# A change to a kernel

A Trainium2 kernel in raw Bass. Each change is traced through the code before it is run; then its result is given, and at the end why.

## The inputs

From the reference program:

~~~python
D_MODEL = 1024
BATCH = 1
SEQ = 512
DEPTH = 2
N_MIXERS = 2
N_NSA_LAYERS = (DEPTH + 1) // 2
N_RG_LAYERS = DEPTH // 2
EPS = 1e-6
NSA_HEADS = 16
NSA_GROUPS = 4
NSA_HPG = NSA_HEADS // NSA_GROUPS
HEAD_DIM = 64
CMP_STRIDE = 16
CMP_BLOCK = 2 * CMP_STRIDE
CMP_HIDDEN = 256
SEL_BLOCK = 64
SEL_TOP_N = 8
WINDOW = 512
Q_BLOCK = 128
N_BRANCH = 3
Q_DIM = NSA_HEADS * HEAD_DIM
KV_DIM = NSA_GROUPS * HEAD_DIM
NSA_IN = Q_DIM + 6 * KV_DIM + N_BRANCH * NSA_HEADS
RNN_WIDTH = 1408
RNN_BLOCKS = 16
RNN_BLOCK_W = RNN_WIDTH // RNN_BLOCKS
CONV_WIDTH = 4
RG_C = 8.0
FFN_HIDDEN = ((8 * D_MODEL // 3 + 255) // 256) * 256
N_ATTN_LAYERS = (DEPTH + 1) // 2
N_RWKV_LAYERS = DEPTH // 2
DA_HEADS = 8
DA_HEAD_DIM = D_MODEL // (2 * DA_HEADS)
DA_QBLOCK = 128
RMS_EPS = 1e-5
RW_HEAD = 64
RW_HEADS = D_MODEL // RW_HEAD
RW_DECAY_LORA = max(32, int(round(1.8 * D_MODEL ** 0.5 / 32)) * 32)
RW_AAA_LORA = max(32, int(round(1.8 * D_MODEL ** 0.5 / 32)) * 32)
RW_GN_EPS = 64e-5
def setup_inputs(seed=0):
    out = dict(first_inputs(seed))
    for name, value in second_inputs(seed + 1).items():
        if name != "x":
            out[name + "_2"] = value
    return out
def setup_inputs(seed=0):
    import zlib
    import numpy as np
    out = dict(_drawn_inputs(seed))
    spreads = {}
    factors = {'nsa_cmp_pos': 3.14,
     'nsa_q_gain': 5.862,
     'nsa_k_gain': 5.378,
     'rg_b_a': 8.0,
     'rg_b_x': 8.0,
     'attn_subln_g_2': 6.655,
     'rw_w1_2': 8.0,
     'rw_w2_2': 8.0,
     'rw_a0_2': 5.053,
     'rw_k_k_2': 7.627,
     'rw_k_a_2': 5.778,
     'rw_lnx_g_2': 21.73,
     'rw_lnx_b_2': 25.229,
     'moe_rg_b_2': 4.776,
     'moe_re_b_2': 6.945}
    for name, (base, spread) in spreads.items():
        noise = np.random.default_rng([zlib.crc32(name.encode()), seed]).standard_normal(out[name].shape)
        drawn = base * np.exp(spread * noise) if base else spread * noise
        out[name] = __import__('jax').numpy.asarray(drawn.astype(out[name].dtype))
    for name, factor in factors.items():
        out[name] = (out[name] * factor).astype(out[name].dtype)
    return out
~~~

## The kernel

This version passes the check below. Parts that the changes do not touch are left out, as marked.

~~~python
import math
from contextlib import ExitStack
import concourse.bass as bass
from concourse import mybir
F32 = mybir.dt.float32
F32R = mybir.dt.float32r
BF16 = mybir.dt.bfloat16
I32 = mybir.dt.int32
U32 = mybir.dt.uint32
P = 128
SEQ = 512
D = 1024
KD = D // P
TC = SEQ // P
HD = 64
# ... lines 16 to 27 left out
    def __init__(self, eng, sem):
        self.eng, self.sem, self.n, self.base = eng, sem, 0, None
    def link(self, ins):
        self.n += 1
        ins.then_inc(self.sem, 1)
        self.eng.wait_ge(self.sem, self.n if self.base is None else self.base + self.n)
        return ins
# ... lines 35 to 62 left out
class EarlyWeights:
    def __init__(self, B, name, st, kt, cols, loads, tile=None):
        self.w = st.enter_context(B.nc.sbuf_tensor(name + "_w0", [P, kt, cols], F32)) if tile is None else tile
        self.loaded = B.sem(name + "_w0_loaded")
        self.loads = loads(self.w, 0)
    def load(self, sp):
        for dst, src in self.loads:
            sp.dma_start(dst, src).then_inc(self.loaded, 16)
def dense(B, name, n, tiles, kt, kp, width, loads, x, act_body=None, dve_body=None, unrolled=False, xhi=None, xlo=None, is_split=False, pool_body=None, dve_head=None, norm=None, early=None, sp_tail=None, slots=None):
    nc, ACT, ALU = B.nc, B.ACT, B.ALU
    with ExitStack() as st:
# ... lines 74 to 82 left out
        ps = st.enter_context(nc.psum_tensor(name + "_ps", [P, 2 * tiles, SEQ], F32))
# ... lines 84 to 111 left out
        def _(pe):
            def products(i, slot, r):
# ... lines 114 to 121 left out
                for o, k in order:
                    cols = slice(o * width, (o + 1) * width)
# ... lines 124 to 129 left out
                    last = nc.tensor.matmul(ps[0:width, slot * tiles + o], wlo[:, slot, k, cols], xhi[:, k], start=False, stop=(k == kt - 1))
# ... lines 131 to 136 stand in the diff
            def take(i, slot):
                act.wait_ge(products_done, i + 1)
                act_body(i, slot, banks(slot)).then_inc(act_done, 1)
            def body(i, slot, r):
                if not first(i):
                    act.wait_ge(products_done, i - 1)
                if is_first(i):
                    src = early.w if early else slots[0]
                    act.wait_ge(early.loaded if early else w_loaded[0], 16 * n_dma)
                    nc.scalar.activation(whi[:, 0, halves[0]], src[:, halves[0]], ACT.Copy).then_inc(hi_half, 1)
                    nc.scalar.activation(whi[:, 0, halves[1]], src[:, halves[1]], ACT.Copy).then_inc(hi_done, 1)
                else:
                    act.wait_ge(w_loaded[slot], (r + 1 - (slot == 0 and early is not None)) * 16 * n_dma)
                    nc.scalar.activation(whi[:, slot], slots[slot], ACT.Copy).then_inc(hi_done, 1)
                if act_body and not (isinstance(i, int) and i == 0):
                    take(i - 1, 1 - slot)
# ... lines 153 to 165 stand in the diff
            if act_body:
                take(n - 1, (n - 1) % 2)
        @block.vector
        def _(dve):
# ... lines 170 to 172 left out
            def body(i, slot, r):
                if is_first(i):
                    src = early.w if early else slots[0]
                    dve.wait_ge(hi_half, 1)
                    nc.vector.tensor_tensor(wlo[:, 0, halves[0]], src[:, halves[0]], whi[:, 0, halves[0]].bitcast(F32), ALU.subtract).then_inc(lo_half, 1)
                    dve.wait_ge(hi_done, 1)
                    nc.vector.tensor_tensor(wlo[:, 0, halves[1]], src[:, halves[1]], whi[:, 0, halves[1]].bitcast(F32), ALU.subtract).then_inc(lo_done, 1)
# ... lines 180 to 183 left out
                    take(i - 1, 1 - slot)
# ... lines 185 to 199 stand in the diff
                            norm.scale(dve, k)
                        if k:
                            dve.wait_ge(x_hi_done, k)
                            norm.remainder(k - 1, xlo[:, k - 1], xhi[:, k - 1]).then_inc(x_split, 1)
# ... lines 204 to 209 stand in the diff
        self.summed_early = summed_early
# ... lines 211 to 232 stand in the diff
        return B.nc.scalar.activation(xhi, self.t[:, k], B.ACT.Identity, bias=B.modT[:, self.layer, self.part, k:k + 1])
    def coefficients(self, dve):
        B, ALU = self.B, self.B.ALU
        B.nc.vector.scalar_tensor_tensor(out=self.coef[:], in0=B.modT[:, self.layer, self.part + 1], scalar=1.0,
# ... lines 237 to 249 stand in the diff
        return B.nc.vector.scalar_tensor_tensor(out=xlo, in0=self.t[:, k], scalar=B.modT[:, self.layer, self.part, k:k + 1],
                                                in1=xhi.bitcast(F32), op0=ALU.add, op1=ALU.subtract)
def constants(B, norm, early):
    nc, A = B.nc, B.A
    ACT, ALU = B.ACT, B.ALU
    with ExitStack() as st:
        ps = st.enter_context(nc.psum_tensor("c_ps", [P, 7, 512], F32))
        xrow = st.enter_context(nc.sbuf_tensor("c_xrow", [P, TC, D], F32))
# ... lines 258 to 263 left out
        psM, psR = ps[:, 6], ps[:, 0]
        x_loaded, v_loaded = B.sem("x_loaded"), B.sem("v_loaded")
        B.cmp_mask = st.enter_context(nc.sbuf_tensor("c_cmp_mask", [P, TC, 32], F32))
        B.router_loaded = nc.alloc_semaphore("router_loaded")
        B.y_dram = nc.dram_tensor("expert_rows", (ROOM * BLK, D), F32, kind="Internal").ap()
        pool_chain, turned, taken, masks_zero = B.sem("c_pool_chain"), B.sem("c_turned"), B.sem("c_taken"), B.sem("c_masks_zero")
        block = st.enter_context(nc.Block())
        B.vec = {}
        dmas = []
        for tile, rows in enumerate(B.vector_rows):
# ... lines 274 to 357 left out
        def _(pe):
# ... lines 359 to 369 left out
            for tile in range(NV):
                last = nc.tensor.transpose(ps[:, 4 + tile // 4, (tile % 4) * P:(tile % 4 + 1) * P], vrow[:, tile, :], B.ident[:])
# ... lines 372 to 374 left out
            for k in range(KD):
                pe.wait_ge(m_loaded[k], 16)
                for t in range(4):
                    last = nc.tensor.matmul(psM[t * 32:(t + 1) * 32], B.cond[:, k:k + 1].broadcast_to([P, 32]), modw[:, k, t * 512:(t + 1) * 512],
                                            start=(k == 0), stop=(k == KD - 1))
# ... lines 380 to 385 stand in the diff
                last = nc.tensor.transpose(psR[:, j * P:(j + 1) * P], modrow[:, j * P:(j + 1) * P], B.ident[:])
            last.then_inc(m_turned, 1)
def add_mixed(B, layer, part, tiles=2):
    nc, ALU = B.nc, B.ALU
    def body(dve, i, slot, ps):
        for o in range(tiles):
            x = B.xT[:, bass.ds(i * tiles + o, 1)]
# ... lines 393 to 395 left out
def ffn(B, layer):
# ... lines 397 to 400 left out
    with ExitStack() as st:
        with ExitStack() as s2:
            normed = s2.enter_context(nc.sbuf_tensor(f"ffn{layer}_normed", [P, KD, SEQ], F32))
            rstd = s2.enter_context(nc.sbuf_tensor(f"ffn{layer}_rstd", [P, SEQ], F32))
# ... lines 405 to 409 left out
        with ExitStack() as s2:
            xhi = s2.enter_context(nc.sbuf_tensor(f"ffn{layer}_xhi", [P, KD, SEQ], F32R))
            xlo = s2.enter_context(nc.sbuf_tensor(f"ffn{layer}_xlo", [P, KD, SEQ], F32R))
            norm = RmsModulate(B, f"n2_{layer}", s2, "norm2_g", layer, 3, normed, rstd[:])
            gated = s2.enter_context(nc.sbuf_tensor(f"ffn{layer}_silu", [P, 2, SEQ], F32))
# ... lines 415 to 434 left out
def nsa(B):
    nc, A, ACT, ALU = B.nc, B.A, B.ACT, B.ALU
    w_in = A["nsa_w_in"][0].rearrange("(k p) n -> p k n", p=P)
    NC = SEQ // 16 - 1
# ... lines 439 to 447 left out
    with ExitStack() as st:
        projT = st.enter_context(nc.sbuf_tensor("nsa_projT", [P, 20, SEQ], F32))
        gates = st.enter_context(nc.sbuf_tensor("nsa_gates", [P, TC, 8, 2, 3], F32))
        vnat = st.enter_context(nc.sbuf_tensor("nsa_vnat", [P, TC, 4, P], F32))
# ... lines 452 to 455 left out
        norm = RmsModulate(B, "n1_0", x_scope, "norm1_g", 0, 0, projT[:, 12:20], projT[:, 11], summed_early=True)
# ... lines 457 to 477 left out
        with ExitStack() as s2:
# ... lines 479 to 487 left out
            dup = s2.enter_context(nc.sbuf_tensor("cp_dup", [P, 4, SEQ], F32))
# ... lines 489 to 651 left out
                def scale(u):
                    t = HEADED[u]
                    dve.wait_ge(spread, u + 1)
                    if u < 8:
                        nc.vector.scalar_tensor_tensor(out=projT[:, t], in0=projT[:, t], scalar=B.cols("q_gain"), in1=psD[:, u % 4],
                                                       op0=ALU.mult, op1=ALU.mult).then_inc(scaled, 1)
                        return
                    b, a = (u - 8) // 2, u % 2
                    nc.vector.scalar_tensor_tensor(out=kz[:, b, a], in0=projT[:, t], scalar=B.cols("k_gain", 1 + b, 1), in1=psD[:, u % 4],
                                                   op0=ALU.mult, op1=ALU.mult).then_inc(scaled, 1)
# ... lines 662 to 711 left out
        sums = sb("sums", [P, 2, 2])
# ... lines 713 to 722 left out
        scored, maxed, exped, inverted, normed, turned = (B.sem("na_" + s) for s in ("scored", "maxed", "exped", "inverted", "normed", "turned"))
# ... lines 724 to 853 left out
            def invert(u):
                dve.wait_ge(exped, 2 * (u + 1))
                V.reciprocal(inv[:, u % 2], sums[:, u % 2]).then_inc(inverted, 1)
# ... lines 857 to 943 left out
def rg_lru(B):
# ... lines 945 to 949 left out
    with ExitStack() as st:
# ... lines 951 to 997 left out
            def link(k, ins):
                ins.then_inc(conv_chain, 1)
                dve.wait_ge(conv_chain, i * 4 + (k + 2))
# ... lines 1001 to 1024 left out
        with ExitStack() as s2:
# ... lines 1026 to 1099 left out
            def _(dve):
# ... lines 1101 to 1121 left out
                for m, group in enumerate(groups):
# ... lines 1123 to 1127 left out
                    for j in group:
                        dve.wait_ge(rooted, j + 1)
# ... lines 1130 to 1140 left out
def add_deepnorm(B):
    nc, ALU = B.nc, B.ALU
    def body(dve, i, slot, ps):
        x = B.xT[:, bass.ds(i * 2, 2)]
# ... lines 1145 to 1173 stand in the diff
                                 scale=B.cols(self.gain, self.layer * KD + k, 1)).then_inc(self.normed, 1)
    def centre(self, dve):
        B, nc, ALU = self.B, self.B.nc, self.B.ALU
# ... lines 1177 to 1190 stand in the diff
    w_o = A["attn_w_o_2"][0].rearrange("(k p) n -> p k n", p=P)
    LAMBDA_INIT = 0.8 - 0.6 * math.exp(0.0)
    SC = HD ** -0.5
    N = KD * TC
    LAST = TC - 1
    with ExitStack() as st:
# ... lines 1197 to 1200 left out
        with ExitStack() as s2:
# ... lines 1202 to 1208 left out
            vnat, onat, sq = sb("vnat", [P, 2, TC, P]), sb("onat", [P, KD, TC, P]), sb("sq", [P, TC, P])
            negm, sums, ssq, lead = sb("negm", [P, 2, 2]), sb("sums", [P, 2, N]), sb("ssq", [P, N]), sb("lead", [P, N])
            t, coef, small, zero = sb("t", [P, 4]), sb("coef", [P, 1]), sb("small", [P, 2, 2]), sb("zero", [P, D])
            psS = s2.enter_context(nc.psum_tensor("da_psS", [P, 2, 2, SEQ], F32))
            psT = s2.enter_context(nc.psum_tensor("da_psT", [P, 2, SEQ], F32))
            psO = s2.enter_context(nc.psum_tensor("da_psO", [P, TC, P], F32))
            psV = s2.enter_context(nc.psum_tensor("da_psV", [P, TC, P], F32))
            scored, maxed, exped, combined, turned, taken, valued, o_taken, squared, v_turned, v_taken = (B.sem("da_" + x) for x in (
                "scored", "maxed", "exped", "combined", "turned", "taken", "valued", "o_taken", "squared", "v_turned", "v_taken"))
            summed, varied, rooted, scaled, o_turned, hi_taken, lo_taken, lam_prod, lam_summed, lam_exp, chain_sem = (B.sem("da_" + x) for x in (
# ... lines 1219 to 1222 left out
            gain = B.cols("attn_subln_g_2", 0, 1)
# ... lines 1224 to 1318 left out
                def root(half):
                    act.wait_ge(varied, half + 1)
                    part = slice(16 * half, 16 * half + 16)
                    nc.scalar.activation(ssq[:, part], ssq[:, part], ACT.Sqrt, scale=1.0 / P, bias=B.eps_ln[:, 0:1]).then_inc(rooted, 1)
# ... lines 1323 to 1350 left out
            def _(dve):
# ... lines 1352 to 1381 left out
                def scale(n):
                    f = lead[:, TC * n:TC * (n + 1)].unsqueeze(2).broadcast_to([P, TC, P])
                    nc.vector.tensor_tensor(onat[:, n], onat[:, n], f, ALU.mult).then_inc(scaled, 1)
# ... lines 1385 to 1423 left out
GROUPS, EPG = 4, 8
EXPERTS = GROUPS * EPG
HID = D // 2
BLK = 32
MAXB = EXPERTS + 2 * SEQ // BLK
ROOM = MAXB + 4
UNITS = 10
PARTS = 3
def norm_moe(B, layer, gain, bias):
    nc, A, ACT, ALU = B.nc, B.A, B.ACT, B.ALU
    N = f"moe{layer}_"
    X = mybir.AxisListType.X
    x_dram = nc.dram_tensor(N + "x_dram", (SEQ, D), F32, kind="Internal").ap()
    y_dram = B.y_dram
    KH = HID // P
    with ExitStack() as st:
# ... lines 1440 to 1444 left out
        with ExitStack() as s2:
            ring = sb(s2, "ring", [P, UNITS, KH, D])
            xrow = ring[:, UNITS - 1]
            L = sb(s2, "L", [P, TC, GROUPS + EXPERTS])
# ... lines 1449 to 1452 left out
            before = sb(s2, "before", [P, P])
# ... lines 1454 to 1457 left out
            pick = sb(s2, "pick", [P, 3, TC, GROUPS, EPG])
            e32 = sb(s2, "e32", [P, 4, EXPERTS])
            blocks = sb(s2, "blocks", [P, EXPERTS], I32)
            ahead = sb(s2, "ahead", [P, TC, EXPERTS])
            where = sb(s2, "where", [P, TC, EXPERTS])
# ... lines 1463 to 1465 left out
            quarter = sb(s2, "quarter", [P, 1], I32)
# ... lines 1467 to 1473 stand in the diff
            xbT = scratch[:, 0:KD * BLK].rearrange("p (k t) -> p k t", t=BLK)
            hT = scratch[:, KD * BLK:KD * BLK + P]
# ... lines 1476 to 1489 stand in the diff
            loaded = [B.sem(f"{N}loaded{u}") for u in range(UNITS)]
# ... lines 1491 to 1511 left out
            def _(sp):
                w_gu, w_down = A["moe_w_gu_2"], A["moe_w_down_2"]
                def load(u):
                    e, part = u // PARTS, u % PARTS
                    rows = w_down[layer, e] if part == 2 else w_gu[layer, e, part * HID:(part + 1) * HID]
# ... lines 1517 to 1529 left out
            def _(pool):
# ... lines 1531 to 1536 left out
                def gather(b, s, j, spare=None):
# ... lines 1538 to 1544 left out
                    nc.gpsimd.indirect_dma_start(out=xg[:, s], out_offset=None, in_=x_dram.rearrange("s (g n) -> (s g) n", g=4),
                                                 in_offset=bass.IndirectOffsetOnAxis(ap=pick_ids[:, s:s + 1].bitcast(U32), axis=0)).then_inc(gathered[s], 16)
                for c in range(TC):
                    pool.wait_ge(x_taken, 2 * c + 2)
                    pool.dma_start(x_dram[c * P:(c + 1) * P, :], xrow[:, c]).then_inc(x_stored, 16)
# ... lines 1550 to 1552 left out
                gather(pairs * 2, 0, pairs, MAXB)
# ... lines 1554 to 1569 stand in the diff
                    if u >= 4:
                        pe.wait_ge(x_taken, u - 3)
                    for k in range(4):
                        last = nc.tensor.transpose(ps[:, 4 + u % 4, k * P:(k + 1) * P], B.xT[:, 4 * q + k, c * P:(c + 1) * P], B.ident[:])
# ... lines 1574 to 1582 stand in the diff
                pe.wait_ge(picked, 1)
                pe.wait_ge(pool_chain, 3)
                both = pick[:, 2].rearrange("p c g e -> p c (g e)")
                nc.tensor.matmul(psC, B.ones[:], both, start=True, stop=True)
# ... lines 1587 to 1616 left out
                pe.wait_ge(down_done, end_of(pe, EXPERTS - 1))
                pe.sem_inc(gu_done[0], 1)
                pe.sem_inc(gu_done[1], 1)
# ... lines 1620 to 1638 stand in the diff
                    nc.scalar.activation(xrow[:, c].rearrange("p (g j i) -> p j g i", g=4, j=KD)[:, 4 * q:4 * q + 4],
                                         ps[:, 4 + u % 4].rearrange("p (j g i) -> p j g i", j=4, g=4), ACT.Copy).then_inc(x_taken, 1)
# ... lines 1641 to 1644 left out
                def gate_and_store(b, s, j):
# ... lines 1646 to 1651 left out
                    nc.scalar.activation(y[:, s], psY, ACT.Copy).then_inc(y_taken, 1)
                    act.wait_ge(y_taken, b + 2)
                    for q in range(4):
                        rows = y_dram[:, q * 256:(q + 1) * 256].rearrange("(b t) n -> t b n", t=BLK)[:, bass.ds(b, 1)].rearrange("t o n -> t (o n)")
# ... lines 1656 to 1662 left out
            def _(dve):
# ... lines 1664 to 1667 left out
                dve.wait_ge(averaged, 1)
                for k in range(KD):
                    V.tensor_tensor(B.xT[:, k], B.xT[:, k], psM, ALU.subtract).then_inc(centred, 1)
# ... lines 1671 to 1674 left out
                link(V.tensor_copy(quarterf[:], quarter[:]))
# ... lines 1676 to 1688 stand in the diff
                    link(V.tensor_tensor(cand, value, wide(top, n), ALU.is_equal))
                    link(V.scalar_tensor_tensor(out=cand, in0=cand, scalar=-64.0, in1=index, op0=ALU.mult, op1=ALU.add))
                    link(V.tensor_reduce(low, cand, X, ALU.min))
                    link(V.tensor_tensor(hot, cand, wide(low, n), ALU.is_equal))
                index4 = iof[:, 0:GROUPS].unsqueeze(1).broadcast_to([P, TC, GROUPS])
                index8 = iof[:, 0:EPG].unsqueeze(1).broadcast_to([P, TC, EPG])
                first_max(lg, index4, g1[:, 0], g1[:, 1], g4[:, 2], g4[:, 2], GROUPS)
                V.tensor_tensor(g4[:, 0], lg, wide(g1[:, 0], GROUPS), ALU.subtract).then_inc(g_shifted, 1)
# ... lines 1697 to 1763 left out
        with ExitStack() as s2:
# ... lines 1765 to 1767 left out
            weighed, summed, turned = (B.sem(N + "c_" + s) for s in ("weighed", "summed", "turned"))
# ... lines 1769 to 1798 left out
        yg, xr, sq, done = sb("yg", [P, 2, TC, D]), sb("xr", [P, TC, D]), sb("sq", [P, D]), sb("done", [P, TC, D])
        gain, bias = sb("gain", [P, D]), sb("bias", [P, D])
        total, less, spare, root, rstd, shift = (sb(x, [P, TC]) for x in ("total", "less", "spare", "root", "rstd", "shift"))
        ps = st.enter_context(nc.psum_tensor(N + "e_ps", [P, 8, 512], F32))
        got = [[B.sem(f"{N}e_got{k}{c}") for c in range(TC)] for k in range(2)]
        rows_loaded, turned, x_taken, joined, summed, centre_ready, squared, rooted, inverted, normed, gained, finished, stored = (
            B.sem(N + "e_" + x) for x in ("rows_loaded", "turned", "x_taken", "joined", "summed", "centre_ready", "squared", "rooted", "inverted", "normed", "gained", "finished", "stored"))
        shift_ready, last_gained = B.sem(N + "e_shift_ready"), B.sem(N + "e_last_gained")
        block = st.enter_context(nc.Block())
        one = lambda T, c: T[:, c:c + 1]
# ... lines 1809 to 1859 left out
            def invert(c):
                dve.wait_ge(rooted, c + 1)
                nc.vector.reciprocal(one(rstd, c), one(root, c)).then_inc(inverted, 1)
                dve.wait_ge(inverted, c + 1)
                nc.vector.tensor_tensor(one(shift, c), one(less, c), one(rstd, c), ALU.mult).then_inc(shift_ready, 1)
# ... lines 1865 to 1882 left out
NCH = SEQ // CH
DECAY = math.exp(-0.5)
def rwkv_operands(B, AR, K, Bt, Vn, bonus, scale, l_dram, xt_dram, x_dram):
# ... lines 1886 to 1889 left out
    WHICH = {KEY: 1, REC: 0, VAL: 2}
# ... lines 1891 to 1893 left out
    with ExitStack() as st:
# ... lines 1895 to 1899 left out
        sq, t = (part(at, 2).rearrange("p (q n) -> p q n", q=2) for at in (3, 5))
# ... lines 1901 to 1912 left out
        V = sb(st, "V", [P, 2, SEQ])
# ... lines 1914 to 1916 left out
        ps = st.enter_context(nc.psum_tensor("ro_ps", [P, 8, SEQ], F32))
        proj, psO, psB, psV = ps[:, 0:2], ps[:, 2:4], ps[:, 2:4], ps[:, 6:8].rearrange("p q (c d) -> p q c d", d=HD)
# ... lines 1919 to 1926 left out
        keyed, k_taken, squared, summed, rooted, inverted, spread = (B.sem("ro_" + x) for x in (
# ... lines 1928 to 1934 left out
        PQ = KD // 2
# ... lines 1936 to 1938 left out
        norm = LayerNorm(B, "l2_0", "ln2_g_2", "ln2_b_2", 0, K, V[:, 0], ps[:, 6], ps[:, 7])
        block = st.enter_context(nc.Block())
        @block.sync
        def _(sp):
# ... lines 1943 to 1946 left out
            for s in range(STEPS):
                if s >= 2:
                    sp.wait_ge(w_split, s - 1)
                src = A["rw_w_rkv_2"][0, WHICH[s // KD]].rearrange("(k p) n -> p k n", p=P)
# ... lines 1951 to 1972 left out
            sp.wait_ge(x_stored, 32)
# ... lines 1974 to 1979 stand in the diff
                for k in range(KD):
# ... lines 1981 to 1990 left out
            def sum_squares(u):
                pe.wait_ge(squared, u + 1)
                nc.tensor.matmul(psN, B.half_in[:, u, 0:16], sq[:, u % 2], start=(u == 0), stop=(u == KD - 1)).then_inc(summed, 1)
            def spread_norm(u):
                pe.wait_ge(inverted, 1)
# ... lines 1996 to 2076 left out
        def _(act):
# ... lines 2078 to 2082 left out
            def split_tile(q, k):
# ... lines 2084 to 2090 left out
                nc.scalar.activation(xhi[:, k], ring[:, n % 3], ACT.Copy).then_inc(x_hi_done, 1)
            def take_outs(u):
                for q, (out, bias) in enumerate(((Bt, "rw_a0_2"), (S, "rw_w0_2"))):
                    act.wait_ge(out_done, 2 * u + q + 1)
                    nc.scalar.activation(out[:, u], psO[:, q], ACT.Sigmoid, bias=B.cols(bias, u, 1)).then_inc(out_taken, 1)
            def exponents(u):
# ... lines 2097 to 2100 left out
                else:
                    act.wait_ge(summed, KD)
                nc.scalar.activation(e[:, u % 2, 0], d[:, u % 2, 0], ACT.Exp, scale=-DECAY)
                nc.scalar.activation(e[:, u % 2, 1], d[:, u % 2, 0], ACT.Exp, scale=DECAY)
                nc.scalar.activation(e2[:, u % 2], d[:, u % 2, 1], ACT.Exp, scale=-DECAY).then_inc(exped, 1)
            def take_values(u):
                act.wait_ge(v_turned, u + 1)
# ... lines 2108 to 2113 stand in the diff
                split_tile(KEY, k)
            act.wait_ge(ring_read, KD)
            nc.scalar.activation(hid_a[:], psHa, ACT.Copy).then_inc(activated, 1)
            act.wait_ge(ring_read, 2 * KD)
            nc.scalar.activation(hid_w[:], psHw, ACT.Tanh).then_inc(activated, 1)
            for s in range(STEPS):
# ... lines 2120 to 2123 left out
                if q == KEY:
                    take_outs(u)
                    act.wait_ge(keyed, u + 1)
                    if u >= 2:
                        act.wait_ge(summed, u - 1)
                    nc.scalar.activation(sq[:, u % 2], At[:, u], ACT.Square).then_inc(squared, 1)
# ... lines 2130 to 2171 left out
        def _(dve):
# ... lines 2173 to 2221 left out
            def finish(u):
                dve.wait_ge(spread, u + 1)
# ... lines 2224 to 2226 left out
                nc.vector.scalar_tensor_tensor(out=At[:, u], in0=At[:, u], scalar=-1.0, in1=e2[:, u % 2], op0=ALU.mult, op1=ALU.mult).then_inc(finished, 1)
# ... lines 2228 to 2235 stand in the diff
# ... lines 2236 to 2280 left out
def rwkv(B):
    nc, A, ACT, ALU = B.nc, B.A, B.ACT, B.ALU
    w_o = A["rw_w_o_2"][0].rearrange("(k p) n -> p k n", p=P)
    with ExitStack() as st:
# ... lines 2285 to 2287 left out
        K = sb(st, "K", [P, KD, SEQ])
        Bt = sb(st, "B", [P, KD, SEQ])
# ... lines 2290 to 2293 left out
        scale = sb(st, "scale", [P, KD, NCH])
        l_dram = [nc.dram_tensor(f"wkv_l{g}", (P, NCH, KD // 2, CH), F32, kind="Internal").ap() for g in range(2)]
        xt_dram = [nc.dram_tensor(f"wkv_xt{g}", (P, 1024), F32, kind="Internal").ap() for g in range(2)]
        x_dram = [nc.dram_tensor(f"wkv_x{g}", (P, 1024), F32, kind="Internal").ap() for g in range(2)]
# ... lines 2298 to 2312 left out
def rwkv_result(B, AR, K, Vn, bonus, mixed_g, g_w1, ohi, olo, early):
    nc, A, ACT, ALU = B.nc, B.A, B.ACT, B.ALU
    RP, PQ = 80, KD // 2
# ... lines 2316 to 2318 left out
    with ExitStack() as st:
        sb = lambda name, shape: st.enter_context(nc.sbuf_tensor("rwy_" + name, shape, F32))
        sums, rstd, gain = sb("sums", [P, 2, KD, NCH]), sb("rstd", [P, KD, NCH]), sb("gain", [P, KD, HD])
        sq = sb("sq", [P, 2, NCH, HD])
        w2, hid = sb("w2", [RP, 2, D]), sb("hid", [RP, 2, SEQ])
        ps = st.enter_context(nc.psum_tensor("rwy_ps", [P, 4, SEQ], F32))
        psO = st.enter_context(nc.psum_tensor("rwy_psO", [P, 2, SEQ], F32))
        psH = st.enter_context(nc.psum_tensor("rwy_psH", [RP, 2, SEQ], F32))
        sem = lambda name: B.sem("rwy_" + name)
        w2_loaded, gain_loaded, hidden, activated, produced, gate_taken = sem("w2_loaded"), sem("gain_loaded"), sem("hidden"), sem("activated"), sem("produced"), sem("gate_taken")
        summed, centred, squared, varied, rooted, chain_sem = sem("summed"), sem("centred"), sem("squared"), sem("varied"), sem("rooted"), sem("chain")
        valued, gained, scaled, added, turned, gated, hi_done = sem("valued"), sem("gained"), sem("scaled"), sem("added"), sem("turned"), sem("gated"), sem("hi_done")
# ... lines 2331 to 2472 left out
    L, X = square(Ls), square(XTs)
# ... lines 2474 to 2516 left out
    PQ, N = 4, 2 * NCH
# ... lines 2518 to 2534 left out
        ps = st.enter_context(nc.psum_tensor("wkv_ps", [P, 8, SEQ], F32))
        sem = lambda name: B.sem("wkv_" + name)
# ... lines 2537 to 2764 left out
    B = Build()
    B.nc, B.A, B.out = nc, A, out
    B.ACT, B.ALU = mybir.ActivationFunctionType, mybir.AluOpType
    held = []
    def sem(name):
        held.append(nc.alloc_semaphore(name))
        return held[-1]
    B.sem = sem
# ... lines 2773 to 2776 left out
    B.recycle = recycle
    def rows(name, ap, n, width=P):
# ... lines 2779 to 2792 left out
    B.upper_copies = ("nsa_q_gain", "nsa_k_gain")
    B.vector_rows = [t0, t1, t2, t3, [flat("ada_b")]]
    def cols(name, start=0, n=None):
        name = {"q_gain": "nsa_q_gain", "k_gain": "nsa_k_gain"}.get(name, name)
        tile, at, count = B.vec[name]
        n = count if n is None else n
        return B.vecT[:, tile * P + at + start:tile * P + at + start + n]
    B.cols = cols
    B.gate_col = lambda layer, part, k: B.modT[:, layer, part, bass.ds(k, 1)]
# ... lines 2802 to 2804 left out
        B.xT = sb("xT", [P, KD, SEQ])
        B.ident = sb("ident", [P, P])
        B.ones_d = sb("ones_d", [P, P])
        B.ones_p = sb("ones_p", [P, P])
        B.ones = sb("ones", [P, P])
        B.head_mean = sb("head_mean", [P, P])
        B.causal = sb("causal", [P, P])
        B.ident_b = sb("ident_b", [P, P], BF16)
        B.causal_b = sb("causal_b", [P, P], BF16)
        B.cmp_mask_b = sb("cmp_mask_b", [P, TC, 32], BF16)
        B.half_in = sb("half_in", [P, 12, 24])
        B.half_out = sb("half_out", [24, 12, 2, 64])
        B.vecT = sb("vecT", [P, NV * P])
        B.cond = sb("cond", [P, KD])
        B.modT = sb("modT", [P, 2, 6, KD])
        B.wr = sb("wr", [P, 2, KD, GROUPS + EXPERTS])
        B.br = sb("br", [1, 2, GROUPS + EXPERTS])
        B.eps_rms = sb("eps_rms", [P, 1])
        B.eps_ln = sb("eps_ln", [P, 1])
        B.eps_gn = sb("eps_gn", [P, 1])
# ... lines 2825 to 2855 left out
~~~

## The check

Each version is built for the chip and then run in the instruction-level simulator with its race detector on. The run must end, and the outputs must be finite and agree with the reference within bounds. A version can fail by a data race, a semaphore race, a deadlock, NaN or inf, wrong values, a read of memory that it has not written, or a refusal by the build. The simulator fills memory that was never written with NaN and refuses most reads of bytes that still belong to an earlier tile.

## Change 1, to the kernel above

~~~diff
--- before.py
+++ after.py
@@ -131,6 +131,7 @@
                 last.then_inc(products_done, 1)
             if norm and not norm.summed_early:
                 norm.sum_squares(pe)
+                norm.spread(pe)
             steps(pe, n, products, unrolled)
         @block.scalar
         def _(act):
@@ -153,13 +154,12 @@
             if norm:
                 if not norm.summed_early:
                     norm.square(act)
+                    norm.root(act)
             elif not is_split:
                 for k in range(kt):
                     nc.scalar.activation(xhi[:, k], x[:, k], ACT.Copy).then_inc(x_hi_done, 1)
             def shifted():
                 if norm:
-                    if not norm.summed_early:
-                        norm.root(act)
                     for k in range(kt):
                         norm.shift(act, k, xhi[:, k]).then_inc(x_hi_done, 1)
             steps(act, n, body, unrolled, shifted)
@@ -185,15 +185,17 @@
             if dve_head:
                 dve_head(dve)
             if norm:
+                if not norm.summed_early:
+                    norm.square_rest(dve)
                 norm.coefficients(dve)
+                if not norm.summed_early:
+                    norm.invert(dve)
             elif not is_split:
                 for k in range(kt):
                     dve.wait_ge(x_hi_done, k + 1)
                     nc.vector.tensor_tensor(xlo[:, k], x[:, k], xhi[:, k].bitcast(F32), ALU.subtract).then_inc(x_split, 1)
             def split():
                 if norm:
-                    if not norm.summed_early:
-                        norm.invert(dve)
                     norm.ready_to_scale(dve)
                     for k in range(kt + 1):
                         if k < kt:
@@ -204,6 +206,14 @@
             steps(dve, n, body, unrolled, split)
             if dve_body:
                 take(n - 1, (n - 1) % 2)
+def sum_by_chunk(B, out, src, k):
+    for c in range(TC):
+        last = B.nc.tensor.matmul(out[c * 32:(c + 1) * 32, 0:P], B.ones_d[:, 0:32], src[:, c * P:(c + 1) * P], start=(k == 0), stop=(k == KD - 1))
+    return last
+def spread_chunks(B, out, rows):
+    for c in range(TC):
+        last = B.nc.tensor.matmul(out[:, c * P:(c + 1) * P], B.ident[:, 32 * c:32 * c + 1].broadcast_to([P, P]), rows, start=True, stop=True)
+    return last
 class RmsModulate:
     def __init__(self, B, name, st, gain, layer, part, scaled, rstd, summed_early=False):
         nc = B.nc
@@ -211,22 +221,35 @@
         self.B, self.gain, self.layer, self.part, self.t, self.rstd = B, gain, layer, part, scaled, rstd
         self.coef = st.enter_context(nc.sbuf_tensor(name + "_coef", [P, KD], F32))
         self.ps = st.enter_context(nc.psum_tensor(name + "_ps", [P, SEQ], F32))
-        self.squared, self.summed, self.rooted, self.coef_ready, self.inverted, self.scaled = (B.sem(f"{name}_{s}") for s in (
-            "squared", "summed", "rooted", "coef_ready", "inverted", "scaled"))
+        self.act_squared, self.dve_squared = B.sem(name + "_act_squared"), B.sem(name + "_dve_squared")
+        self.summed, self.rooted, self.coef_ready, self.inverted, self.spreaded, self.scaled = (B.sem(f"{name}_{s}") for s in (
+            "summed", "rooted", "coef_ready", "inverted", "spreaded", "scaled"))
+        self.on_act = [k for k in range(KD) if summed_early or k % 2 == 0]
+        self.on_dve = [k for k in range(KD) if k not in self.on_act]
     def square(self, act):
         B = self.B
-        for k in range(KD):
-            B.nc.scalar.activation(self.t[:, k], B.xT[:, k], B.ACT.Square).then_inc(self.squared, 1)
+        for k in self.on_act:
+            B.nc.scalar.activation(self.t[:, k], B.xT[:, k], B.ACT.Square).then_inc(self.act_squared, 1)
+    def square_rest(self, dve):
+        B = self.B
+        for k in self.on_dve:
+            B.nc.vector.tensor_tensor(self.t[:, k], B.xT[:, k], B.xT[:, k], B.ALU.mult).then_inc(self.dve_squared, 1)
     def sum_squares(self, pe):
         B = self.B
         for k in range(KD):
-            pe.wait_ge(self.squared, k + 1)
-            last = B.nc.tensor.matmul(self.ps[:], B.ones_d[:], self.t[:, k], start=(k == 0), stop=(k == KD - 1))
+            if k in self.on_act:
+                pe.wait_ge(self.act_squared, self.on_act.index(k) + 1)
+            else:
+                pe.wait_ge(self.dve_squared, self.on_dve.index(k) + 1)
+            last = sum_by_chunk(B, self.ps, self.t[:, k], k)
         last.then_inc(self.summed, 1)
+    def spread(self, pe):
+        pe.wait_ge(self.inverted, 1)
+        spread_chunks(self.B, self.ps, self.rstd[:, 0:P]).then_inc(self.spreaded, 1)
     def root(self, act):
         B = self.B
         act.wait_ge(self.summed, 1)
-        B.nc.scalar.activation(self.rstd, self.ps[:], B.ACT.Sqrt, bias=B.eps_rms[:, 0:1]).then_inc(self.rooted, 1)
+        B.nc.scalar.activation(self.rstd[:, 0:P], self.ps[:, 0:P], B.ACT.Sqrt, bias=B.eps_rms[:, 0:1]).then_inc(self.rooted, 1)
     def shift(self, act, k, xhi):
         B = self.B
         act.wait_ge(self.scaled, k + 1)
@@ -237,13 +260,13 @@
                                          in1=B.cols(self.gain, self.layer * KD, KD), op0=ALU.add, op1=ALU.mult).then_inc(self.coef_ready, 1)
     def invert(self, dve):
         dve.wait_ge(self.rooted, 1)
-        self.B.nc.vector.reciprocal(self.rstd, self.rstd).then_inc(self.inverted, 1)
+        self.B.nc.vector.reciprocal(self.rstd[:, 0:P], self.rstd[:, 0:P]).then_inc(self.inverted, 1)
     def ready_to_scale(self, dve):
         dve.wait_ge(self.coef_ready, 1)
-        dve.wait_ge(self.inverted, 1)
+        dve.wait_ge(self.spreaded, 1)
     def scale(self, dve, k):
         B, ALU = self.B, self.B.ALU
-        B.nc.vector.scalar_tensor_tensor(out=self.t[:, k], in0=B.xT[:, k], scalar=self.coef[:, k:k + 1], in1=self.rstd,
+        B.nc.vector.scalar_tensor_tensor(out=self.t[:, k], in0=B.xT[:, k], scalar=self.coef[:, k:k + 1], in1=self.ps[:],
                                          op0=ALU.mult, op1=ALU.mult).then_inc(self.scaled, 1)
     def remainder(self, k, xlo, xhi):
         B, ALU = self.B, self.B.ALU
@@ -380,6 +403,7 @@
                 if k == 1:
                     norm.sum_squares(pe)
             last.then_inc(m_summed, 1)
+            norm.spread(pe)
             pe.wait_ge(taken, KD)
             pe.wait_ge(m_rowed, 1)
             for j in range(4):
@@ -1145,29 +1169,40 @@
         return nc.vector.scalar_tensor_tensor(out=x, in0=x, scalar=ALPHA, in1=ps, op0=ALU.mult, op1=ALU.add)
     return body
 class LayerNorm:
-    def __init__(self, B, name, gain, bias, layer, sq, rstd, sums, squares):
+    def __init__(self, B, name, gain, bias, layer, sq, rows, sums, squares):
         self.B, self.gain, self.bias, self.layer = B, gain, bias, layer
-        self.sq, self.rstd, self.sums, self.squares = sq, rstd, sums, squares
-        self.averaged, self.centred, self.squared, self.varied, self.rooted, self.inverted, self.scaled, self.normed = (B.sem(f"{name}_{s}") for s in (
-            "averaged", "centred", "squared", "varied", "rooted", "inverted", "scaled", "normed"))
+        self.sq, self.mean, self.rstd, self.sums, self.squares = sq, rows[:, 0:P], rows[:, P:2 * P], sums, squares
+        self.summed, self.mean_taken, self.averaged, self.centred, self.squared, self.varied = (B.sem(f"{name}_{s}") for s in (
+            "summed", "mean_taken", "averaged", "centred", "squared", "varied"))
+        self.rooted, self.inverted, self.spreaded, self.scaled, self.normed = (B.sem(f"{name}_{s}") for s in (
+            "rooted", "inverted", "spreaded", "scaled", "normed"))
     def sum(self, pe):
-        B, nc = self.B, self.B.nc
+        B = self.B
         for k in range(KD):
-            last = nc.tensor.matmul(self.sums, B.ones_d[:], B.xT[:, k], start=(k == 0), stop=(k == KD - 1))
-        last.then_inc(self.averaged, 1)
+            last = sum_by_chunk(B, self.sums, B.xT[:, k], k)
+        last.then_inc(self.summed, 1)
+        pe.wait_ge(self.mean_taken, 1)
+        spread_chunks(B, self.sums, self.mean).then_inc(self.averaged, 1)
         for k in range(KD):
             pe.wait_ge(self.squared, k + 1)
-            last = nc.tensor.matmul(self.squares, B.ones_d[:], self.sq[:, k], start=(k == 0), stop=(k == KD - 1))
+            last = sum_by_chunk(B, self.squares, self.sq[:, k], k)
         last.then_inc(self.varied, 1)
+    def spread(self, pe):
+        pe.wait_ge(self.inverted, 1)
+        spread_chunks(self.B, self.squares, self.rstd).then_inc(self.spreaded, 1)
     def square(self, act):
         B, nc, ACT = self.B, self.B.nc, self.B.ACT
+        act.wait_ge(self.summed, 1)
+        nc.scalar.activation(self.mean, self.sums[:, 0:P], ACT.Copy).then_inc(self.mean_taken, 1)
         for k in range(KD):
             act.wait_ge(self.centred, k + 1)
             nc.scalar.activation(self.sq[:, k], B.xT[:, k], ACT.Square).then_inc(self.squared, 1)
+    def root(self, act):
+        B, nc, ACT = self.B, self.B.nc, self.B.ACT
+        act.wait_ge(self.varied, 1)
+        nc.scalar.activation(self.rstd, self.squares[:, 0:P], ACT.Sqrt, bias=B.eps_ln[:, 0:1]).then_inc(self.rooted, 1)
     def affine(self, act):
         B, nc, ACT = self.B, self.B.nc, self.B.ACT
-        act.wait_ge(self.varied, 1)
-        nc.scalar.activation(self.rstd, self.squares, ACT.Sqrt, bias=B.eps_ln[:, 0:1]).then_inc(self.rooted, 1)
         for k in range(KD):
             act.wait_ge(self.scaled, k + 1)
             nc.scalar.activation(B.xT[:, k], B.xT[:, k], ACT.Identity, bias=B.cols(self.bias, self.layer * KD + k, 1),
@@ -1177,14 +1212,15 @@
         dve.wait_ge(self.averaged, 1)
         for k in range(KD):
             nc.vector.tensor_tensor(B.xT[:, k], B.xT[:, k], self.sums, ALU.subtract).then_inc(self.centred, 1)
+    def invert(self, dve):
+        dve.wait_ge(self.rooted, 1)
+        self.B.nc.vector.reciprocal(self.rstd, self.rstd).then_inc(self.inverted, 1)
     def scale(self, dve):
         B, nc, ALU = self.B, self.B.nc, self.B.ALU
-        dve.wait_ge(self.rooted, 1)
-        nc.vector.reciprocal(self.rstd, self.rstd).then_inc(self.inverted, 1)
-        dve.wait_ge(self.inverted, 1)
+        dve.wait_ge(self.spreaded, 1)
         dve.wait_ge(self.centred, KD)
         for k in range(KD):
-            nc.vector.tensor_tensor(B.xT[:, k], B.xT[:, k], self.rstd, ALU.mult).then_inc(self.scaled, 1)
+            nc.vector.tensor_tensor(B.xT[:, k], B.xT[:, k], self.squares, ALU.mult).then_inc(self.scaled, 1)
 def diff_attention(B):
     nc, A, ACT, ALU = B.nc, B.A, B.ACT, B.ALU
     w_qkv = A["attn_w_qkv_2"][0].rearrange("(k p) n -> p k n", p=P)
@@ -1467,7 +1503,7 @@
             quarterf = sb(s2, "quarterf", [P, 1])
             slot_hot = sb(s2, "slot_hot", [P, 2 * TC, BLK])
             xg = sb(s2, "xg", [P, 2, D // 4])
-            LT = xg[0:GROUPS + EXPERTS].rearrange("p s n -> p (s n)")
+            LT = xg[:, 0]
             pick_ids = sb(s2, "pick_ids", [P, 2], I32)
             scratch = sb(s2, "scratch", [P, KD * BLK + 3 * P])
             hot = scratch[:, 0:2 * TC * (MAXB + 2)].rearrange("p (u b) -> p u b", u=2 * TC)
@@ -1476,14 +1512,16 @@
             gated, h = (scratch[:, c:c + P].rearrange("p (a n) -> p a n", a=2) for c in (KD * BLK + P, KD * BLK + 2 * P))
             y = sb(s2, "y", [P, 2, D // 4])
             sq = (xrow[:, 0, 0:SEQ], xrow[:, 1, 0:SEQ])
-            rstd = xrow[:, 2, 0:SEQ]
+            mean, rstd = xrow[:, 2, 0:P], xrow[:, 2, P:2 * P]
             ps = s2.enter_context(nc.psum_tensor(N + "ps", [P, 8, 512], F32))
-            psM, psV, psLT, psI = ps[:, 0], ps[:, 1], ps[0:GROUPS + EXPERTS, 2], ps[:, 2]
-            psL = ps[:, 3].rearrange("p (c n) -> p c n", c=8)[:, 0:TC]
+            psM, psV, psI = ps[:, 0], ps[:, 1], ps[:, 2]
+            psLT = [ps[q * HD:q * HD + GROUPS + EXPERTS, 2, 0:SEQ // 2] for q in range(2)]
+            psL = [ps[:, bank, 0:2 * HD].rearrange("p (c n) -> p c n", c=2) for bank in (3, 0)]
             psR, psC = (ps[:, b, 0:TC * EXPERTS].rearrange("p (c e) -> p c e", c=TC) for b in (0, 1))
             psGU, psY = ps[:, 3:5, 0:P], ps[:, 5, 0:D // 4]
-            averaged, centred, squared, varied, rooted, inverted, scaled, normed, logits_summed, logits_taken = (B.sem(N + s) for s in (
-                "averaged", "centred", "squared", "varied", "rooted", "inverted", "scaled", "normed", "logits_summed", "logits_taken"))
+            summed, mean_taken, averaged, centred, squared, varied, rooted, inverted, spreaded = (B.sem(N + s) for s in (
+                "summed", "mean_taken", "averaged", "centred", "squared", "varied", "rooted", "inverted", "spreaded"))
+            scaled, normed, logits_summed, logits_taken = (B.sem(N + s) for s in ("scaled", "normed", "logits_summed", "logits_taken"))
             x_turned, x_taken, x_stored, logits_done, chain_sem, pool_chain = (B.sem(N + s) for s in ("x_turned", "x_taken", "x_stored", "logits_done", "chain", "pool_chain"))
             g_shifted, g_exped, e_shifted, e_exped, picked, ranked = (B.sem(N + s) for s in ("g_shifted", "g_exped", "e_shifted", "e_exped", "picked", "ranked"))
             hots_ready, ids_summed, token_ready, plan_ready = (B.sem(N + s) for s in ("hots_ready", "ids_summed", "token_ready", "plan_ready"))
@@ -1554,16 +1592,22 @@
             @block.tensor
             def _(pe):
                 for k in range(KD):
-                    last = nc.tensor.matmul(psM, B.ones_d[:], B.xT[:, k], start=(k == 0), stop=(k == KD - 1))
-                last.then_inc(averaged, 1)
+                    last = sum_by_chunk(B, psM, B.xT[:, k], k)
+                last.then_inc(summed, 1)
+                pe.wait_ge(mean_taken, 1)
+                spread_chunks(B, psM, mean).then_inc(averaged, 1)
                 for k in range(KD):
                     pe.wait_ge(squared, k + 1)
-                    nc.tensor.matmul(psV, B.ones_d[:], sq[k % 2], start=(k == 0), stop=(k == KD - 1)).then_inc(varied, 1)
+                    sum_by_chunk(B, psV, sq[k % 2], k).then_inc(varied, 1)
+                pe.wait_ge(inverted, 1)
+                spread_chunks(B, psV, rstd).then_inc(spreaded, 1)
                 pe.wait_ge(B.router_loaded, 16 * 8)
-                nc.tensor.matmul(psLT, B.br[:, layer], B.ones[0:1, 0:1].broadcast_to([1, SEQ]), start=True, stop=False)
+                for q in range(2):
+                    nc.tensor.matmul(psLT[q], B.br[:, layer], B.ones[0:1, 0:1].broadcast_to([1, SEQ // 2]), start=True, stop=False)
                 for k in range(KD):
                     pe.wait_ge(normed, k + 1)
-                    last = nc.tensor.matmul(psLT, B.wr[:, layer, k], B.xT[:, k], start=False, stop=(k == KD - 1))
+                    for q in range(2):
+                        last = nc.tensor.matmul(psLT[q], B.wr[:, layer, k], B.xT[:, k, q * 256:(q + 1) * 256], start=False, stop=(k == KD - 1))
                 last.then_inc(logits_summed, 1)
                 def turn_rows(u):
                     c, q = u // 2, u % 2
@@ -1574,9 +1618,10 @@
                     last.then_inc(x_turned, 1)
                 turn_rows(0)
                 turn_rows(1)
-                pe.wait_ge(logits_taken, 1)
+                pe.wait_ge(logits_taken, 2)
                 for c in range(TC):
-                    last = nc.tensor.transpose(psL[:, c, 0:36], LT[:, c * P:(c + 1) * P], B.ident[0:36, 0:36])
+                    rows = slice(HD * (c // 2), HD * (c // 2) + GROUPS + EXPERTS)
+                    last = nc.tensor.transpose(psL[c // 2][:, c % 2, 0:36], LT[rows, (c % 2) * P:(c % 2 + 1) * P], B.ident[rows, rows])
                 last.then_inc(logits_done, 1)
                 for u in range(2, 2 * TC):
                     turn_rows(u)
@@ -1620,19 +1665,22 @@
                 pe.sem_inc(down_done, 1)
             @block.scalar
             def _(act):
+                act.wait_ge(summed, 1)
+                nc.scalar.activation(mean, psM[:, 0:P], ACT.Copy).then_inc(mean_taken, 1)
                 for k in range(KD):
                     act.wait_ge(centred, k + 1)
                     if k >= 2:
                         act.wait_ge(varied, k - 1)
                     nc.scalar.activation(sq[k % 2], B.xT[:, k], ACT.Square).then_inc(squared, 1)
                 act.wait_ge(varied, KD)
-                nc.scalar.activation(rstd[:], psV, ACT.Sqrt, bias=B.eps_ln[:, 0:1]).then_inc(rooted, 1)
+                nc.scalar.activation(rstd, psV[:, 0:P], ACT.Sqrt, bias=B.eps_ln[:, 0:1]).then_inc(rooted, 1)
                 for k in range(KD):
                     act.wait_ge(scaled, k + 1)
                     nc.scalar.activation(B.xT[:, k], B.xT[:, k], ACT.Identity, bias=B.cols(bias, layer * KD + k, 1),
                                          scale=B.cols(gain, layer * KD + k, 1)).then_inc(normed, 1)
                 act.wait_ge(logits_summed, 1)
-                nc.scalar.activation(LT, psLT, ACT.Copy).then_inc(logits_taken, 1)
+                for q in range(2):
+                    nc.scalar.activation(LT[q * HD:q * HD + GROUPS + EXPERTS], psLT[q], ACT.Copy).then_inc(logits_taken, 1)
                 for u in range(2 * TC):
                     c, q = u // 2, u % 2
                     act.wait_ge(x_turned, u + 1)
@@ -1676,13 +1724,14 @@
                 link(V.memset(e32[:, 2], 1.0))
                 link(V.memset(ahead[:, 0], 0.0))
                 dve.wait_ge(rooted, 1)
-                V.reciprocal(rstd[:], rstd[:]).then_inc(inverted, 1)
-                dve.wait_ge(inverted, 1)
+                V.reciprocal(rstd, rstd).then_inc(inverted, 1)
+                dve.wait_ge(spreaded, 1)
                 dve.wait_ge(centred, KD)
                 for k in range(KD):
-                    V.tensor_tensor(B.xT[:, k], B.xT[:, k], rstd[:], ALU.mult).then_inc(scaled, 1)
+                    V.tensor_tensor(B.xT[:, k], B.xT[:, k], psV, ALU.mult).then_inc(scaled, 1)
                 dve.wait_ge(logits_done, 1)
-                link(V.tensor_copy(L[:], psL[:, :, 0:36]))
+                V.tensor_copy(L[:, 0:2], psL[0][:, :, 0:36])
+                link(V.tensor_copy(L[:, 2:4], psL[1][:, :, 0:36]))
                 lg = L[:, :, 0:GROUPS]
                 def first_max(value, index, top, low, cand, hot, n):
                     link(V.tensor_reduce(top, value, X, ALU.max))
@@ -1974,6 +2023,7 @@
         @block.tensor
         def _(pe):
             norm.sum(pe)
+            norm.spread(pe)
             pe.wait_ge(lora_loaded, 64)
             def inner(q):
                 psH, weights = ((psHa, a1), (psHw, w1))[q]
@@ -2108,6 +2158,7 @@
                 nc.scalar.activation(Vn[:, u], psV[:, u % 2], ACT.Copy).then_inc(v_taken, 1)
             norm.square(act)
             split_weights(0)
+            norm.root(act)
             split_weights(1)
             norm.affine(act)
             for k in range(KD):
@@ -2228,8 +2279,9 @@
             link(nc.vector.tensor_scalar(one_less[:], B.cols("rw_k_a_2"), -1.0, 1.0, ALU.mult, ALU.add))
             norm.centre(dve)
             split_weights(0)
+            norm.invert(dve)
+            norm.scale(dve)
             split_weights(1)
-            norm.scale(dve)
             split_tiles(KEY)
             for q in ("a", "w"):
                 for k in range(KD):
~~~

### Trace

1. Hunks in order.
- `dense`, PE/ACT/DVE: `spread`, `root`, `square_rest` and `invert` go before `steps`.
- Helpers: `sum_by_chunk` writes four 32-partition strips of columns 0:128; `spread_chunks` writes columns c*128 of all partitions.
- `RmsModulate`: semaphore `squared` is split into `act_squared`/`dve_squared`, and `spreaded` is new. `rstd` shrinks to 0:P, and `scale` reads `self.ps`.
- `constants`: `norm.spread(pe)` after `m_summed`.
- `LayerNorm`: mean and rstd live in `rows`; `summed`, `mean_taken`, `spreaded` are new.
- `norm_moe`: `LT` is `xg[:, 0]`, `psLT` is two halves in bank 2, `psL` is banks 3 and 0, and the norm changes likewise.
- `rwkv_operands`: `spread`, `root`, `invert` placed; `scale` moves before `split_weights(1)`.

2. Helper arithmetic. For c=0..3, `out[c*32:(c+1)*32, 0:P]` takes `ones_d[:, 0:32]` (K=128, M=32) against `src[:, c*P:(c+1)*P]`. Strips start at 0, 32, 64, 96. Does one strip's start at k=0 clear another's accumulation? The Trainium skill's PSUM page gives the zero region as bank times quadrants written, so strip c clears only quadrant c. After k=7, all 128 partitions of columns 0:128 hold chunk sums.

3. `spread_chunks`: the stationary is column 32c of `ident` broadcast to 128 columns, so out[m, n] = rows[32c, n]. Row 32c is the first of strip c: 0, 32, 64, 96. The result in columns c*128.. is chunk c on every partition, the layout the old full matmul gave. Each start=True clears bits in the bank, but data stays and nothing accumulates. `rows` is written on all partitions, so zero weights meet no NaN.

4. `RmsModulate` in the non-early `dense`. `on_act` = 0,2,4,6; `on_dve` = 1,3,5,7. PE at k=0 waits `act_squared` 1, k=1 `dve_squared` 1, k=4 `act_squared` 3, k=7 `dve_squared` 4. Each semaphore has one incrementing engine.
The cycle question: ACT does `square`, then `root` waits `summed`. DVE does `square_rest`, `coefficients`, `invert` on `rooted`. PE does `sum_squares`, then `spread` on `inverted`. The chain is squares, summed, rooted, inverted, spreaded; no member waits for a product or weight split. `dve_head` runs before `square_rest`; its body is left out, though before the change it also preceded the DVE's contribution.

5. Memory there. `spread` overwrites `self.ps` after ACT's root read, since `inverted` follows `rooted`. `scale` overwrites `self.t[:, k]` with the squares; PE has read them because `spreaded` follows the sums on PE, whose matmuls complete in order. `scale` takes `in0=B.xT` in SBUF and `in1=self.ps[:]`, one PSUM tensor input, which is legal. Nothing writes that bank afterwards; `dense` products go to their own `ps`.

6. The early case. `on_act` is all eight, so `sum_squares` waits `act_squared` 1..8 as before. PSUM is 7 banks of `c_ps` plus one of `norm.ps`, unchanged. PE increments `m_summed`, then waits `inverted`, then waits `taken` and `m_rowed` and turns rows. Can `invert` be behind `m_turned` on DVE? The DVE and ACT parts of `constants` are left out. `ready_to_scale` previously needed `inverted`, and `dense` skips `invert` when `summed_early`, so it exists there; its place relative to `m_turned` is unseen. `m_summed` is signalled before the new wait, so modulation copies do not depend on it. A residual risk, not a finding. `norm.ps` was made with `x_scope`, like `xhi`'s norm, so it is live in the later `dense`.

7. `LayerNorm`. PE: eight sums into ps[:, 6], `summed`. ACT copies `sums[:, 0:P]` to V[:, 0, 0:128], `mean_taken`. PE spreads over bank 6, `averaged`. DVE `centre` reads bank 6. The spread overwrites bytes only after ACT's copy. Then squares into bank 7, `varied`; ACT `root` into V[:, 0, 128:256]; DVE reciprocal; PE spread into bank 7; DVE `scale` reads bank 7. No other engine touches these banks in between.

8. Order in `rwkv_operands`. ACT: square, split 0, root, split 1, affine. DVE: centre, split 0, invert, scale, split 1, `split_tiles(KEY)`. PE: sum, spread, then `inner`. DVE `scale` needs only `spreaded` and `centred` 8, not affine, so ACT may sit in split 1 meanwhile. The `split_weights` bodies are left out, but split 0 on each engine keeps its old place relative to the other, and PE products come later. Could PE write bank 7 while `scale` still reads it? `psV` is ps[:, 6:8]; its transposes follow products that need DVE's `split_tiles`, which is behind `scale` in the DVE FIFO.

9. `norm_moe` norm. `xrow` is [P, 4, 1024]; `sq` uses rows 0 and 1, `mean` row 2 columns 0:128, `rstd` 128:256: disjoint. `varied` increments once per k on the fourth matmul, so `act.wait_ge(varied, k - 1)` at k=2 (1) and k=7 (6) still frees `sq[k % 2]`. ACT root waits 8. `xrow[:, 2]` is rewritten at u=4, after `x_turned` 5, which PE issues after both spreads. `psM` spread waits `mean_taken`; `psV` spread waits `inverted`, hence after root. DVE multiplies from `psV`, one PSUM input.

10. Router logits. `psLT[0]` is partitions 0:36, `psLT[1]` 64:100, bank 2, columns 0:256. q=0 occupies quadrants 0-1, q=1 quadrants 2-3, so the two starts do not clear each other. At k=7, q=1 has the stop and increments `logits_summed`; PE completes in order, so q=0 is finished. ACT copies both on matching partitions, `logits_taken` reaches 2, and PE waits 2.

11. Transposes: c=0,1 use rows 0:36, c=2,3 rows 64:100, with columns 0:128 or 128:256. That is tokens 0,128,256,384 respectively. `B.ident[rows, rows]` is a diagonal block, an identity on the same partitions. Start partition 64 selects another row tile, and the PSUM page warns that different row tiles must not write one bank together. Here c=0,1 go to bank 3 and c=2,3 to bank 0, so the pairs are apart. Next is `turn_rows(2)` into bank 6. Is bank 0 free? DVE's centring reads precede `scaled`, `normed` and `logits_summed`.

12. DVE copies L[:, 0:2] with no increment and L[:, 2:4] with `link`. Does the reduce see the first copy? The wait in `link` covers the second copy's completion and VectorE is strict FIFO, so the earlier copy is finished. `psR` shares bank 0 and `psC` bank 1; the PE wait `picked` before `psC` follows the L copies. `psR`'s write is left out, but ranking depends on `pick` too. `xg` gathers need the plan, later than `logits_done`.

13. Unseen users of removed names (`norm.squared`, old `LT`) cannot be checked; printed uses are all converted. The semaphore count grows by a few per phase, with `recycle` in place; the total cannot be formed.

14. Weighing: no printed line gives a failure. The riskiest new access is the row-tile transposes at partition 64, closed by `for bank in (3, 0)`. The open point is where `invert` stands in `constants`; if anything fails, a deadlock there is likeliest. The forecast is a pass.

Verdict before the run: it passes the check (chance of passing: 77 in 100).

### Result

The version passed the check. It also gave the right result on a Trainium2 chip.

## Why change 1 passed

A near version failed with a data race:

~~~text
PsumBankConflict: PSUM bank conflict (core 0): PE WRITE(moe0_ps) and the earlier PE WRITE(moe0_ps) both use PSUM bank 3, partitions 0-31, and nothing orders them: the earlier instruction is PE instruction #7765 and engine PE is only synchronized with PE instructions through #7755. PSUM collision: two Tensor Engine matmuls from different row tiles (stationary operands at SBUF partitions 0 and 64, tiling mode 64x128) write the same PSUM bank quadrant (partitions 0-127 and 0-127) without ordering. The PE array runs different row tiles of one tiling mode concurrently; on trn2 this is NRT error 1004 (PSUM_COLLISION) at 4 or more fp32 columns per matmul and silently wrong sums at 1-2 columns.
[cut]
~~~

From that version to this one:

~~~diff
--- before.py
+++ after.py
@@ -1517,5 +1517,5 @@
             psM, psV, psI = ps[:, 0], ps[:, 1], ps[:, 2]
             psLT = [ps[q * HD:q * HD + GROUPS + EXPERTS, 2, 0:SEQ // 2] for q in range(2)]
-            psL = ps[:, 3].rearrange("p (c n) -> p c n", c=8)[:, 0:TC]
+            psL = [ps[:, bank, 0:2 * HD].rearrange("p (c n) -> p c n", c=2) for bank in (3, 0)]
             psR, psC = (ps[:, b, 0:TC * EXPERTS].rearrange("p (c e) -> p c e", c=TC) for b in (0, 1))
             psGU, psY = ps[:, 3:5, 0:P], ps[:, 5, 0:D // 4]
@@ -1622,5 +1622,5 @@
                 for c in range(TC):
                     rows = slice(HD * (c // 2), HD * (c // 2) + GROUPS + EXPERTS)
-                    last = nc.tensor.transpose(psL[:, c, 0:36], LT[rows, (c % 2) * P:(c % 2 + 1) * P], B.ident[rows, rows])
+                    last = nc.tensor.transpose(psL[c // 2][:, c % 2, 0:36], LT[rows, (c % 2) * P:(c % 2 + 1) * P], B.ident[rows, rows])
                 last.then_inc(logits_done, 1)
                 for u in range(2, 2 * TC):
@@ -1731,5 +1731,6 @@
                     V.tensor_tensor(B.xT[:, k], B.xT[:, k], psV, ALU.mult).then_inc(scaled, 1)
                 dve.wait_ge(logits_done, 1)
-                link(V.tensor_copy(L[:], psL[:, :, 0:36]))
+                V.tensor_copy(L[:, 0:2], psL[0][:, :, 0:36])
+                link(V.tensor_copy(L[:, 2:4], psL[1][:, :, 0:36]))
                 lg = L[:, :, 0:GROUPS]
                 def first_max(value, index, top, low, cand, hot, n):
~~~

The easiest break is in the router logits. `LT` now holds tokens 0-255 on partitions 0-35 and tokens 256-511 on partitions 64-99, so the four transposes read `LT[rows, ...]` and `B.ident[rows, rows]` from two start partitions, 0 for c=0,1 and 64 for c=2,3. Those are two row tiles of the PE array.

The deciding rule is on the Trainium skill's PSUM page, and the message repeats it: two TensorE writes from different row tiles of one tiling mode into one bank and quadrant may run at once and collide.

The line that keeps this right is `psL = [... for bank in (3, 0)]`, with `psL[c // 2]` in the transpose. Start partition 0 writes only bank 3 and start partition 64 only bank 0. Two `tensor_copy` instructions then gather both banks into `L`, the second under `link`.

The near version put all four into `ps[:, 3]`. Its message reports PE against PE on bank 3, with stationary operands at partitions 0 and 64; the pair is likely c=1 and c=2, which no wait separates. Each of these transposes writes 36 fp32 columns, in the range where the message gives error 1004.

Bank 0 is free by then: centring has read `psM` before `scaled`, `normed` and `logits_summed`.

The trace in hindsight. The forecast was right. Step 11 decided it: it saw that start partition 64 selects another row tile, cited the PSUM rule, and closed it with banks 3 and 0. Step 14 named the same place as the riskiest, and the near version failed exactly there. Step 6 rested on left-out lines for where `invert` stands in `constants`; the pass settles that no deadlock arises there in the simulator, and the chip run agrees. Steps 4, 8, 12 and 13 also leaned on unseen bodies: `dve_head`, `split_weights`, the write of `psR`, and unseen users of removed names. The pass shows no fault from them.

To carry over. When a change moves some TensorE operands to another start partition (here 64 beside 0), check that matmuls or transposes from the different row tiles of one tiling mode write different PSUM banks or quadrants, or are ordered by a wait or an explicit drain. Issue order on the PE queue is not enough.
